# A change to a kernel

A Trainium2 kernel in raw Bass. Each change is traced through the code before it is run; then its result is given, and at the end why.

## The inputs

From the reference program:

~~~python
D_MODEL = 1024
BATCH = 1
SEQ = 512
DEPTH = 1
HEAD_DIM = 64
ATTN_SCALE = HEAD_DIM ** -0.5
QBLK = 128
A_HEADS = 8
A_LATENT = 128
IDX_HEADS = 8
IDX_DIM = 64
IDX_SCALE = (IDX_HEADS * IDX_DIM) ** -0.5
TOPK_MAX = 256
B_HEADS = 4
C_GROUPS = ((128, 1), (512, 4), (2048, 16))
C_HEADS_PER_GROUP = 4
C_HEADS = C_HEADS_PER_GROUP * len(C_GROUPS)
N_BUCKETS = 32
MAX_DISTANCE = 2048
N_BIAS_HEADS = A_HEADS + B_HEADS + C_HEADS
D_FF = -(-8 * D_MODEL // (3 * 256)) * 256
N_BRANCH = 3
IN_SPLITS = (A_HEADS * HEAD_DIM, A_LATENT, IDX_HEADS * IDX_DIM, IDX_DIM, IDX_HEADS,
             B_HEADS * 2 * HEAD_DIM, B_HEADS * 2 * HEAD_DIM, B_HEADS * 2 * HEAD_DIM,
             C_HEADS * HEAD_DIM, C_HEADS * HEAD_DIM, C_HEADS * HEAD_DIM,
             D_MODEL, D_MODEL, D_MODEL)
IN_WIDTH = sum(IN_SPLITS)
EPS = 1e-6
kernel_name = 'hybrid_dsa_diff_dilated_gated_block'
_drawn_inputs = setup_inputs
def setup_inputs(seed: int = 0) -> dict:
    key = jax.random.key(seed)
    ks = jax.random.split(key, 24)
    f32 = jnp.float32
    nrm = lambda k, shape, s: jax.random.normal(k, shape, f32) * s
    gain = lambda k, shape: 1.0 + 0.02 * jax.random.normal(k, shape, f32)
    L, D = DEPTH, D_MODEL
    return {
        'x': nrm(ks[0], (BATCH, SEQ, D), 1.0),
        'c': nrm(ks[1], (BATCH, D), 1.0),
        'w_ada': nrm(ks[2], (L, D, 6 * D), D ** -0.5),
        'b_ada': nrm(ks[3], (L, 6 * D), 0.02),
        'g_norm1': gain(ks[4], (L, D)),
        'w_in': nrm(ks[5], (L, D, IN_WIDTH), D ** -0.5),
        'w_uk': nrm(ks[6], (L, A_HEADS, HEAD_DIM, A_LATENT), HEAD_DIM ** -0.5),
        'w_uv': nrm(ks[7], (L, A_HEADS, A_LATENT, HEAD_DIM), A_LATENT ** -0.5),
        'g_kv': gain(ks[8], (L, A_LATENT)),
        'lam_q1': nrm(ks[9], (L, HEAD_DIM), 0.1),
        'lam_k1': nrm(ks[10], (L, HEAD_DIM), 0.1),
        'lam_q2': nrm(ks[11], (L, HEAD_DIM), 0.1),
        'lam_k2': nrm(ks[12], (L, HEAD_DIM), 0.1),
        'g_subln': gain(ks[13], (L, 2 * HEAD_DIM)),
        'w_branch_a': nrm(ks[14], (L, A_HEADS * HEAD_DIM, D), (A_HEADS * HEAD_DIM) ** -0.5),
        'w_branch_b': nrm(ks[15], (L, B_HEADS * 2 * HEAD_DIM, D), (B_HEADS * 2 * HEAD_DIM) ** -0.5),
        'w_branch_c': nrm(ks[16], (L, C_HEADS_PER_GROUP * HEAD_DIM, D), (C_HEADS_PER_GROUP * HEAD_DIM) ** -0.5),
        'w_out': nrm(ks[17], (L, D, D), D ** -0.5),
        'g_norm2': gain(ks[18], (L, D)),
        'w_gate_up': nrm(ks[19], (L, D, 2 * D_FF), D ** -0.5),
        'w_down': nrm(ks[20], (L, D_FF, D), D_FF ** -0.5),
        'rel_bias': nrm(ks[21], (N_BUCKETS, N_BIAS_HEADS), 0.5),
        'g_final': gain(ks[22], (D,)),
    }
def setup_inputs(seed=0):
    import zlib
    import numpy as np
    out = dict(_drawn_inputs(seed))
    spreads = {}
    factors = {'g_norm1': 4.097,
     'g_kv': 8.0,
     'lam_q1': 22.987,
     'lam_k1': 34.566,
     'lam_k2': 40.128,
     'g_subln': 28.778,
     'g_norm2': 4.641,
     'g_final': 8.138,
     'lam_q2': 8.0}
    for name, (base, spread) in spreads.items():
        noise = np.random.default_rng([zlib.crc32(name.encode()), seed]).standard_normal(out[name].shape)
        drawn = base * np.exp(spread * noise) if base else spread * noise
        out[name] = __import__('jax').numpy.asarray(drawn.astype(out[name].dtype))
    for name, factor in factors.items():
        out[name] = (out[name] * factor).astype(out[name].dtype)
    return out
~~~

## The kernel

This version passes the check below. Parts that the changes do not touch are left out, as marked.

~~~python
from contextlib import ExitStack
import concourse.bass as bass
from concourse import mybir
F32 = mybir.dt.float32
F32R = mybir.dt.float32r
ALU = mybir.AluOpType
ACT = mybir.ActivationFunctionType
P = 128
D = 1024
S = 512
KT = D // P
NBLK = S // P
DH = 64
A_H, B_H, C_H = 8, 4, 4
DFF = 2816
FT = DFF // P
CW = 256
TOPK = 128
ROUNDS = TOPK // 8
EPS = 1e-6
ATTN_SCALE = DH ** -0.5
IDX_SCALE = (8 * 64) ** -0.5
LAM_INIT = 0.8 - 0.6
BIG = 1e30
UNSEEN = -3.0e38
TAKEN = -3.4e38
COL_AQ, COL_AKV, COL_IQ, COL_IKW = 0, 512, 640, 1152
COL_BQ, COL_BK, COL_BV = 1224, 1736, 2248
COL_CQ, COL_CK, COL_CV = 2760, 3528, 4296
COL_Z = 5064
W_AB, W_C0, W_C1 = 640, 384, 256
ROW_AB, ROW_C0, ROW_C1, ROW_C2, ROW_W = 0, 640, 1024, 1280, 1536
CH_A, CH_CQK, CH_CV, CH_BQK, CH_BV, CH_Z, CH_OUT, CH_GU, CH_DN, CH_END = 0, 6, 12, 14, 18, 20, 44, 48, 70, 82
TL_A, TL_CQK, TL_CV, TL_BQK, TL_BV, TL_ATT = 0, 14, 26, 34, 42, 50
MIX_C1, MIX_A, MIX_B, N_MIX = 16, 32, 64, 80
N_STEP = 88
STEP_OC = 44
NL_RING, NLB_RING = 4, 7
def transposed_upto(v):
    return min(v - 3 if v < MIX_B else v - 2, N_MIX - 1)
def multiplied_upto(v):
    return min((v - 3 if v < MIX_B else v - 2) - 1, N_MIX - 1)
def transposes_at(v):
    return range(max(transposed_upto(v - 1) + 1, 0), transposed_upto(v) + 1)
def products_at(v):
    return range(max(multiplied_upto(v - 1) + 1, 0), multiplied_upto(v) + 1)
def subs_of(v):
    return [v] if v < MIX_B else [MIX_B + 2 * (v - MIX_B), MIX_B + 2 * (v - MIX_B) + 1]
def mix_of(k):
    return k if k < MIX_B else MIX_B + (k - MIX_B) // 2
def blk_of(v):
    return v // 4 if v < MIX_A else v % 4
def width_of(v):
    if v < MIX_C1:
        return P if v < 4 else 2 * P
    if v < MIX_A:
        return 2 * P
    return P * (v % 4 + 1)
def qlat_at(v):
    return (v - 30) // 4 if 30 <= v < 62 and (v - 30) % 4 == 0 else None
def uv_after(p):
    return (p - 36) // 4 if 36 <= p <= 64 and p % 4 == 0 else None
def ob_at(v):
    return (v - 73) // 4 if 73 <= v <= 85 and (v - 73) % 4 == 0 else None
# ... lines 65 to 77 left out
ATT_TILE = attention_tiles()
TL_Z = TL_ATT + len(ATT_TILE)
TL_OUT = TL_Z + 48
TL_GU = TL_OUT + 8
TL_DN = TL_GU + 44
assert TL_Z % 2 == 0
def use(n, i=0, per=0):
    assert per % 2 == 0
    return n % 2, n // 2 + (per // 2) * i
def hybrid_block(nc, a, out):
    ctx = ExitStack()
    def place(name, at_kb, shape, dt=F32):
        return nc.alloc_sbuf_tensor_at(name, shape, dt, offset=16512 + int(at_kb * 1024))
    def sem(name):
        return ctx.enter_context(nc.semaphore(name))
    with ctx:
        h_hi = place("h_hi", 0, [P, KT, S], F32R)
# ... lines 95 to 102 left out
        R = 84.5
        x_nat = place("x_nat", R + 33, [P, NBLK, D])
        junk = [place(f"junk{b}", R + 49 + 4 * b, [P, D]) for b in range(2)]
        prow = place("prow", R + 57, [P, P])
# ... lines 107 to 109 left out
        lamv = place("lamv", R + 71.5, [P, 4, DH])
        lamj = place("lamj", R + 73, [P, 2, DH])
        x_T = place("x_T", R + 0, [P, KT, S])
        ada1 = [place(f"ada1_{k}", (0, 8, 16, 24, 48, 56, 64, 72)[k], [P, 2 * D]) for k in range(KT)]
        ada1_sum = place("ada1_sum", R + 103, [P, 2 * D])
        aq_T = place("aq_T", R + 0, [P, 4, S])
        kv_T = place("kv_T", R + 8, [P, S])
        kv_nat = place("kv_nat", R + 10, [P, NBLK, P])
# ... lines 118 to 172 left out
        def col(n):
            taken[0] += n
            assert taken[0] <= 768
            return cst[:, taken[0] - n:taken[0]]
        pcol = col(81)
        b_ada, g_n1, g_n2, g_fin, c_col, g_sub = (pcol[:, 0:48], pcol[:, 48:56], pcol[:, 56:64], pcol[:, 64:72],
                                                  pcol[:, 72:80], pcol[:, 80:81])
        c_exp, c_act, mod, amp1, amp2 = col(8), col(8), col(48), col(8), col(8)
        shift1, scale1, gate1, shift2, scale2, gate2 = (mod[:, 8 * j:8 * j + 8] for j in range(6))
        g_sub_s = col(1)
        ms_x, rs_x, ms_kv, rs_kv, ms_n, rs_n = (col(4) for _ in range(6))
# ... lines 184 to 188 left out
        lam_s, lam_e, neg_lam = col(2), col(2), col(1)
        def bank(name):
            return ctx.enter_context(nc.psum_tensor(name, [P, S], F32))
# ... lines 192 to 196 left out
        rows_ab = nc.dram_tensor("rows_ab", [A_H + B_H, P, W_AB], F32, kind="Internal").ap()
        rows_c0 = nc.dram_tensor("rows_c0", [C_H, P, W_C0], F32, kind="Internal").ap()
        rows_c1 = nc.dram_tensor("rows_c1", [C_H, P, W_C1], F32, kind="Internal").ap()
        rows_c2 = nc.dram_tensor("rows_c2", [C_H, P, W_C1], F32, kind="Internal").ap()
        far_dram = nc.dram_tensor("far_rows", [S, CW + 8], F32, kind="Internal").ap()
# ... lines 202 to 206 left out
        vec_in = sem("vec_in")
        x_in = [sem("x_in0"), sem("x_in1")]
        oh_in = sem("oh_in")
        small_in = sem("small_in")
        ada1_in = [sem(f"ada1_in{k}") for k in range(KT)]
        ada1_added = sem("ada1_added")
        ada2_in = [sem("ada2_in0"), sem("ada2_in1")]
        ada2_added = sem("ada2_added")
        mod_made = sem("mod_made")
# ... lines 216 to 225 left out
        lam_dot = sem("lam_dot")
# ... lines 227 to 230 left out
        x_sq = sem("x_sq")
        pow_in = sem("pow_in")
        pow_out = sem("pow_out")
        x_scaled = sem("x_scaled")
        xt_made = sem("xt_made")
        xt_read = [sem("xt_read_act"), sem("xt_read_dve")]
        h_tmp_made = sem("h_tmp_made")
        h_hi_made = sem("h_hi_made")
        h_ready = sem("h_ready")
# ... lines 240 to 298 left out
        def wait_tile_made(eng, t, i=0, per=0):
            b, k = use(t, i, per)
            eng.wait_ge(tile_made[b], k + 1)
        def xt_bank(kt):
            return [s_ps[0], s_ps[1], t_ps[0], t_ps[1]][kt % 4]
        def wait_tile_out(eng, t):
            b, k = use(t)
            eng.wait_ge(tile_out[b], k + 1)
        def nl_of(k):
            if k < MIX_B:
                return nl[k % NL_RING], (k - NL_RING if k >= NL_RING else None)
            j = k - MIX_B
            b = (nlb + nl)[j % NLB_RING]
            if j < 3:
                return b, None
            return b, (MIX_B - 7 + j if j < 7 else mix_of(k - NLB_RING))
        def table_of(v):
            w = width_of(v)
            if v < MIX_C1:
                return tab_near[:, v % 4, 2 * P - w:2 * P]
            if v < MIX_A:
                return tab_far[:, v % 4, :]
            return tab[(v // 4) % 2][:, S - w:S]
        w_in = a["w_in"][0]
        def cols(c0, n):
            return w_in[:, c0:c0 + n].rearrange("(k p) n -> p k n", p=P)
        @block.sync
        def _(sp):
            n_loaded = [0, 0]
            def load(n, parts):
                s, k = use(n)
                if k:
                    sp.wait_ge(w_split[s], k)
                for kt, c0, src in parts:
                    sp.dma_start(w_raw[s][:, 0:kt, c0:c0 + src.shape[2]], src).then_inc(w_loaded[s], 16)
                    n_loaded[s] += 1
            for b in range(2):
                sp.dma_start(x_nat[:, 2 * b:2 * b + 2, :],
                             a["x"][0, 2 * b * P:2 * (b + 1) * P].rearrange("(b p) d -> p b d", p=P)) \
                    .then_inc(x_in[b], 16)
            for k in range(KT):
                sp.dma_start(ada1[k][:], a["w_ada"][0][k * P:(k + 1) * P, 0:2 * D]).then_inc(ada1_in[k], 16)
            load(0, [(KT, 0, cols(COL_IQ, CW))])
            load(1, [(KT, 0, cols(COL_IQ + CW, CW))])
            load(2, [(KT, 0, cols(COL_AKV, P)), (KT, P, cols(COL_IKW, 72))])
# ... lines 344 to 368 left out
            def toeplitz(rows, first, n_rows, w):
                pitch = rows.shape[2]
                dims = [[pitch - 1, P]] + ([[P * pitch, n_rows]] if n_rows > 1 else []) + [[1, w]]
                return bass.AP(tensor=rows.tensor, offset=first * P * pitch + P - 1, ap=dims)
# ... lines 373 to 389 left out
            with sp.Fori(0, 4) as i:
                def load_z(j, src, kt=KT):
                    s, k = use(CH_Z + j, i, 6)
                    sp.wait_ge(w_split[s], k)
                    if j == 1:
                        sp.sem_inc(z_step, 1)
                        sp.wait_ge(ob_scaled, B_H)
                    sp.dma_start(w_raw[s][:, 0:kt, :], src.rearrange("(k p) n -> p k n", p=P)) \
                        .then_inc(w_loaded[s], 16)
                def load_ada_z(j):
                    if j < 2:
                        sp.wait_ge(mod_made, i + 1)
                    else:
                        sp.wait_ge(ada2_added, 8 * i + 2 * (j - 1))
                    sp.dma_start(ada2[j % 2][:], a["w_ada"][0][2 * j * P:2 * (j + 1) * P, bass.ds(i * D + 2 * D, D)]
                                 .rearrange("(k p) n -> p k n", p=P)).then_inc(ada2_in[j % 2], 16)
# ... lines 406 to 414 left out
                load_z(5, a["w_branch_c"][0][:, bass.ds(i * CW, CW)], 2)
            def load_main(n, src):
                s, k = use(n)
                sp.wait_ge(w_split[s], k)
                sp.dma_start(w_raw[s][:, 0:src.shape[0] // P, :], src.rearrange("(k p) n -> p k n", p=P)) \
                    .then_inc(w_loaded[s], 16)
# ... lines 421 to 442 left out
        def _(pool):
# ... lines 444 to 452 left out
            for j, n in enumerate(("lam_q1", "lam_k1", "lam_q2", "lam_k2")):
                pool.dma_start(lamv[:, j, :], a[n].to_broadcast([P, DH])).then_inc(small_in, 16)
            pool.dma_start(gkv[:], a["g_kv"].to_broadcast([P, P])).then_inc(small_in, 16)
            pool.wait_ge(pool_seq, 2)
            pool.affine_select(out=seen[:], in_=seen[:], compare_op=ALU.is_ge, fill=UNSEEN, base=S - P,
                               pattern=[[-1, S]], channel_multiplier=1).then_inc(seen_made, 1)
            def power(n, dst, src, w):
                pool.wait_ge(pow_in, n)
                pool.tensor_tensor(dst, src, half[:, 0:w], ALU.pow).then_inc(pow_out, 1)
# ... lines 462 to 464 left out
            def mask_table(v):
                h, i = divmod(v - MIX_A, 4)
                if i == 0:
                    return
                w = width_of(v)
                off = P * i * (i + 1) // 2 - P
                pool.wait_ge(tab_in[h % 2], 16 * (h // 2 + 1))
                pool.wait_ge(mask_ready, 1)
                pool.wait_ge(shifted, max(v - 1, MIX_A))
                pool.tensor_tensor(tm[v % 2][:, 0:w], table_of(v), score[:, off:off + w], ALU.add) \
                    .then_inc(masked, 1)
# ... lines 476 to 491 left out
            def add_squares(m, total, src, made):
                pool.wait_ge(made, m + 1)
                n = 2 + 2 * (total + m)
                if m:
                    pool.tensor_tensor(sq_t[:], src, src, ALU.mult).then_inc(pool_seq, 1)
                    pool.wait_ge(pool_seq, n + 1)
                    pool.tensor_tensor(sq_acc[:], sq_acc[:], sq_t[:], ALU.add).then_inc(pool_seq, 1)
                else:
                    pool.tensor_tensor(sq_acc[:], src, src, ALU.mult).then_inc(pool_seq, 2)
                pool.wait_ge(pool_seq, n + 2)
# ... lines 502 to 510 left out
        def _(pe):
            def chunk_ready(n, i=0, per=0):
                s, k = use(n, i, per)
                pe.wait_ge(w_split[s], k + 1)
                return s
            def tile_start(t, i=0, per=0):
                b, k = use(t, i, per)
                if t >= 2:
                    pe.wait_ge(tile_out[b], k)
                return b
# ... lines 521 to 534 left out
            def project_values(n, t, strided):
                s = chunk_ready(n)
                for r in range(NBLK):
# ... lines 538 to 547 left out
                    mm.then_inc(tile_made[b], 1)
            def project_two(n, t, i=0, per=0, tper=0, mw=(P, P), x=(h_hi, h_lo), kts=straight, ready=None):
                s = chunk_ready(n, i, per)
                for m in range(2):
                    project(s, t + m, *x, kts, m * P, mw[m], i, tper, ready=None if m else ready)
            def mod_columns(sums, n, m0, i=0):
                for m in range(n):
                    mm = pe.matmul(mod_ps[:, bass.ds(m0 + m + 8 * i, 1)], sums[:, m * P:(m + 1) * P], ones[:, 0:1],
                                   start=True, stop=True)
                mm.then_inc(mod_made, 1)
            pe.wait_ge(vec_in, 16 * 6)
            pe.wait_ge(consts, 4)
            pe.transpose(s_ps[0][:, 0:81], prow[0:81, :], ident[0:81, 0:81]).then_inc(pe0, 1)
            pe.wait_ge(oh_in, 32)
            for j in range(3):
                pe.matmul([t_ps[0], t_ps[1], s_ps[1]][j][0:24, :], relb[:, :], onehot[:, j * S:(j + 1) * S],
                          start=True, stop=True).then_inc(pe0, 1)
            pe.wait_ge(x_scaled, NBLK)
            pe.wait_ge(brow_out, 3)
            for kt in range(KT):
                if kt >= 4:
                    pe.wait_ge(xt_read[kt % 2], kt // 2 - 1)
                for r in range(NBLK):
                    mm = pe.transpose(xt_bank(kt)[:, r * P:(r + 1) * P], x_nat[:, r, kt * P:(kt + 1) * P], ident[:])
                mm.then_inc(xt_made, 1)
            pe.wait_ge(ada1_added, KT)
            mod_columns(ada1_sum, 16, 0)
            project_two(0, 0, ready=h_ready)
            project_two(1, 2)
            project_two(2, 4, mw=(P, 72))
# ... lines 578 to 611 left out
            def near(t, h):
                return cqk[DH * (h % 2):DH * (h % 2) + DH, t + h // 2, :]
# ... lines 614 to 684 left out
            def latent_queries(h):
                b = tile_start(ATT_TILE["qlat", h])
                if h == 0:
                    pe.wait_ge(wu_in, 32)
                d0 = DH * (h % 2)
                pe.matmul(tile_ps[b][:], w_uk[d0:d0 + DH, h // 2, :], aq_T[d0:d0 + DH, h // 2, :],
                          start=True, stop=True).then_inc(tile_made[b], 1)
            def up_values(h):
                b = tile_start(ATT_TILE["uv", h])
                pe.wait_ge(olat_in, h + 1)
                pe.matmul(tile_ps[b][0:DH, :], w_uv[:, h, :], olat[:], start=True, stop=True) \
                    .then_inc(tile_made[b], 1)
            def transpose_c(t):
                b = tile_start(ATT_TILE["oc", t])
                pe.wait_ge(oc_mixed, 1)
                for r in range(NBLK):
                    mm = pe.transpose(tile_ps[b][:, r * P:(r + 1) * P], o_near[:, r, t * P:(t + 1) * P], ident[:])
                mm.then_inc(tile_made[b], 1)
            def transpose_b(h):
                b = tile_start(ATT_TILE["ob", h])
                pe.wait_ge(ob_scaled, h + 1)
                for r in range(NBLK):
                    mm = pe.transpose(tile_ps[b][:, r * P:(r + 1) * P], olat[:, r * P:(r + 1) * P], ident[:])
                mm.then_inc(tile_made[b], 1)
# ... lines 709 to 754 left out
            def sum_squares(n):
                pe.wait_ge(squared, n)
                for r in range(NBLK):
                    mm = pe.matmul(t_ps[0][:, r:r + 1], sq_acc[:, r * P:(r + 1) * P], ones[:, 0:1],
                                   start=True, stop=True)
                mm.then_inc(ssq_made, 1)
# ... lines 761 to 792 left out
        def _(act):
            def make_hi(n, t_before, i=0, per=0, tper=0, used=None, kt=KT):
                s, k = use(n, i, per)
                act.wait_ge(w_loaded[s], (k + 1) * 16 + (16 if s == 0 and n >= 2 else 0))
                if used is not None:
                    act.wait_ge(dn_used, used)
                elif t_before is not None:
                    wait_tile_made(act, t_before, i, tper)
                nc.scalar.activation(w_hi[s][:, 0:kt, :], w_raw[s][:, 0:kt, :], ACT.Copy).then_inc(w_hi_made[s], 1)
            def evacuate(t, dst, scale=1.0, i=0, per=0, width=S, parts=P):
                wait_tile_made(act, t, i, per)
                b = t % 2
                nc.scalar.activation(dst, tile_ps[b][0:parts, 0:width], ACT.Copy, scale=scale) \
                    .then_inc(tile_out[b], 1)
            for r0, n, src in ((72, 8, a["c"][0]), (48, 8, a["g_norm1"][0]), (0, 48, a["b_ada"][0]),
                               (56, 8, a["g_norm2"][0]), (64, 8, a["g_final"]), (80, 1, a["g_subln"][0])):
                act.dma_start(prow[r0:r0 + n, :], src.rearrange("(r n) -> r n", n=P)).then_inc(vec_in, 16)
            act.wait_ge(cols_ready, 1)
            act.activation(c_exp, c_col, ACT.Exp, scale=-1.0).then_inc(c_exp_made, 1)
            for b in range(NBLK):
                if b % 2 == 0:
                    act.wait_ge(x_in[b // 2], 16)
                if b >= 2:
                    act.wait_ge(x_sq, b - 1)
                act.activation(junk[b % 2][:], x_nat[:, b, :], ACT.Square, scale=D ** -0.5,
                               accum_out=ms_x[:, b:b + 1]).then_inc(x_sq, 1)
            for j, ps in enumerate((t_ps[0], t_ps[1], s_ps[1])):
                act.wait_ge(pe0, j + 2)
                act.activation(brow[:, j * S:(j + 1) * S], ps[0:24, :], ACT.Copy).then_inc(brow_out, 1)
            act.wait_ge(brow_out, 3)
            for rows, r0, c0 in ((rows_c0, A_H + B_H, ROW_C0), (rows_c1, A_H + B_H + C_H, ROW_C1),
                                 (rows_c2, A_H + B_H + 2 * C_H, ROW_C2), (rows_ab, 0, ROW_AB)):
                n, _, w = rows.shape
                act.dma_start(rows, brow[r0:r0 + n, c0:c0 + w].unsqueeze(1).to_broadcast([n, P, w])) \
                    .then_inc(rows_stored, 16)
            for kt in range(0, KT, 2):
                act.wait_ge(xt_made, kt + 1)
                act.activation(x_T[:, kt, :], xt_bank(kt)[:], ACT.Copy).then_inc(xt_read[0], 1)
            act.wait_ge(lam_dot, 1)
            act.activation(lam_e, lam_s, ACT.Exp).then_inc(lam_exped, 1)
            for kt in range(KT):
                act.wait_ge(h_tmp_made, kt + 1)
                act.activation(h_hi[:, kt, :], x_T[:, kt, :], ACT.Copy).then_inc(h_hi_made, 1)
                if kt == 3:
                    make_hi(0, None)
            make_hi(1, None)
            for t in (0, 1):
                evacuate(t, iq_T[:, t, :])
            make_hi(2, 1)
# ... lines 842 to 847 left out
            act.activation(ik_T[DH:P, :], tile_ps[1][0:DH, :], ACT.Copy)
            act.activation(iw_T[64:72, :], tile_ps[1][64:72, :], ACT.Copy, scale=IDX_SCALE).then_inc(tile_out[1], 1)
            make_hi(4, 5)
            for t in (6, 7):
# ... lines 852 to 856 left out
            for b in range(NBLK):
                act.activation(junk[0][:, b * P:(b + 1) * P], t_ps[0][:, b * P:(b + 1) * P], ACT.Square, scale=P ** -0.5,
                               accum_out=ms_kv[:, b:b + 1]).then_inc(kv_sq, 1)
            make_hi(6, 9)
            act.wait_ge(rows_stored, 16 * 4)
# ... lines 862 to 890 left out
            def exponentials(k):
                act.wait_ge(shifted, k + 1)
                b = nl_of(k)[0][:, 0:width_of(mix_of(k))]
                act.activation(b, b, ACT.Exp, bias=negmax[:, k:k + 1], scale=-1.0,
                               accum_out=expsum[:, k:k + 1]).then_inc(exped, 1)
            def copy_transposed(v):
                w = width_of(v)
                act.wait_ge(transposed, v + 1)
                if v >= 2:
                    u = v - 2
                    if u % 4 == 3:
                        act.wait_ge(o_made[u // 4 % 2], u // 4 // 2 + 1)
                    else:
                        act.wait_ge(pt_used, u + 1 - (u + 1) // 4)
                act.activation(pt[v % 2][:, 0:w], t_ps[v % 2][:, 0:w], ACT.Copy).then_inc(pt_ready, 1)
            def split_hi(name, dst, parts=P, scale=1.0):
                t = ATT_TILE[name]
                wait_tile_made(act, t)
                act.activation(dst, tile_ps[t % 2][0:parts, :], ACT.Copy, scale=scale).then_inc(att_hi, 1)
# ... lines 910 to 950 left out
                def gates(j, dst, after):
                    for m in range(2):
                        b, k = use(TL_Z + after + m, i, 12)
                        act.wait_ge(tile_out[b], k + 1)
                        t = TL_Z + 2 * j + m
                        wait_tile_made(act, t, i, 12)
                        act.activation(dst[:, m, :], tile_ps[t % 2][:], ACT.Sigmoid).then_inc(tile_out[t % 2], 1)
# ... lines 958 to 976 left out
            for kt in range(KT):
# ... lines 978 to 980 left out
                for dst in (n_u[kt % 2][:], h_hi[:, kt, :]):
                    act.activation(dst, n_t[:, kt, :], ACT.Identity, bias=shift2[:, kt:kt + 1],
                                   scale=amp2[:, kt:kt + 1]).then_inc(h2_hi_made, 1)
            with act.Fori(0, 11) as i:
                make_hi(CH_GU + 1, TL_GU - 1, i, 2, 4)
# ... lines 986 to 991 left out
                for m in range(2):
                    b, k = use(TL_GU + 2 + m, i, 4)
                    act.wait_ge(tile_out[b], k + 1)
                    act.activation(f_hi[:, bass.ds(2 * i + m, 1), :], f_t[:, m, :], ACT.Copy).then_inc(f_hi_made, 1)
            for m in range(4):
                for c in range(3):
# ... lines 998 to 1005 left out
                for half_ in range(2):
                    t = 2 * m + half_
                    act.wait_ge(x2_made, t + 1)
                    act.activation(x2g[:, t, :], x1[:, t, :], ACT.Copy, scale=g_fin[:, t:t + 1]).then_inc(x2g_made, 1)
            act.wait_ge(pow_out, 8)
            for b in range(NBLK):
                act.wait_ge(ot_made, 2 * b + 1)
                act.activation(o_nat[:, b, 0:512], [s_ps[0], s_ps[1]][b % 2][:], ACT.Copy,
                               scale=rs_n[:, b:b + 1]).then_inc(o_done[0], 1)
        @block.vector
        def _(dve):
            steps = [0]
            def link(ins):
                steps[0] += 1
                ins.then_inc(dve_seq, 1)
                dve.wait_ge(dve_seq, steps[0])
            def make_lo(n, i=0, per=0, kt=KT):
                s, k = use(n, i, per)
                dve.wait_ge(w_hi_made[s], k + 1)
                dve.tensor_tensor(w_lo[s][:, 0:kt, :], w_raw[s][:, 0:kt, :], w_hi[s][:, 0:kt, :].bitcast(F32),
                                  ALU.subtract) \
                    .then_inc(w_split[s], 1)
# ... lines 1028 to 1031 left out
            link(dve.tensor_scalar(c_exp, c_exp, 1.0, None, ALU.add))
            link(dve.reciprocal(c_exp, c_exp))
            link(dve.tensor_tensor(c_act, c_exp, c_col, ALU.mult))
            dve.wait_ge(x_sq, NBLK)
            dve.tensor_scalar(ms_x, ms_x, EPS, None, ALU.add).then_inc(pow_in, 1)
            dve.wait_ge(small_in, 16 * 5)
            for j in range(2):
                ins = dve.tensor_tensor_reduce(out=lamj[:, j, :], in0=lamv[:, 2 * j, :], in1=lamv[:, 2 * j + 1, :],
                                               scale=1.0, scalar=0.0, op0=ALU.mult, op1=ALU.add,
                                               accum_out=lam_s[:, j:j + 1])
            ins.then_inc(lam_dot, 1)
            dve.tensor_scalar(g_sub_s, g_sub, 1.0 - LAM_INIT, None, ALU.mult)
            dve.wait_ge(pow_out, 1)
            for b in range(NBLK):
                dve.tensor_scalar(x_nat[:, b, :], x_nat[:, b, :], rs_x[:, b:b + 1], None, ALU.mult) \
                    .then_inc(x_scaled, 1)
            for kt in range(1, KT, 2):
                dve.wait_ge(xt_made, kt + 1)
                dve.tensor_copy(x_T[:, kt, :], xt_bank(kt)[:]).then_inc(xt_read[1], 1)
            for k in range(KT):
                dve.wait_ge(ada1_in[k], 16)
                if k:
                    dve.wait_ge(ada1_added, k)
                    dve.scalar_tensor_tensor(out=ada1_sum[:], in0=ada1[k][:], scalar=c_act[:, k:k + 1],
                                             in1=ada1_sum[:], op0=ALU.mult, op1=ALU.add).then_inc(ada1_added, 1)
                else:
                    dve.tensor_scalar(ada1_sum[:], ada1[0][:], c_act[:, 0:1], None, ALU.mult).then_inc(ada1_added, 1)
            dve.wait_ge(mod_made, 1)
            link(dve.tensor_tensor(mod[:, 0:16], mod_ps[:, 0:16], b_ada[:, 0:16], ALU.add))
            link(dve.scalar_tensor_tensor(out=amp1, in0=scale1, scalar=1.0, in1=g_n1, op0=ALU.add, op1=ALU.mult))
            dve.wait_ge(xt_read[0], KT // 2)
            dve.wait_ge(xt_read[1], KT // 2)
            for kt in range(KT + 1):
                if kt < KT:
                    dve.tensor_scalar(x_T[:, kt, :], x_T[:, kt, :], amp1[:, kt:kt + 1], shift1[:, kt:kt + 1],
                                      ALU.mult, ALU.add).then_inc(h_tmp_made, 1)
                if kt:
                    k = kt - 1
                    dve.wait_ge(h_hi_made, k + 1)
                    dve.tensor_tensor(h_lo[:, k, :], x_T[:, k, :], h_hi[:, k, :].bitcast(F32), ALU.subtract) \
                        .then_inc(h_ready, 1)
                if kt == 4:
                    make_lo(0)
            dve.wait_ge(lam_exped, 1)
            link(dve.tensor_tensor(neg_lam, lam_e[:, 1:2], lam_e[:, 0:1], ALU.subtract))
            dve.tensor_scalar(neg_lam, neg_lam, -LAM_INIT, None, ALU.add)
            for n in range(1, 6):
                make_lo(n)
            dve.wait_ge(akv_t, 2)
            dve.tensor_copy(i_w, t_ps[1][:, 0:32])
            dve.wait_ge(kv_sq, NBLK)
            dve.tensor_scalar(ms_kv, ms_kv, EPS, None, ALU.add).then_inc(pow_in, 1)
            dve.wait_ge(pow_out, 2)
            for b in range(NBLK):
                ins = dve.scalar_tensor_tensor(out=kv_nat[:, b, :], in0=t_ps[0][:, b * P:(b + 1) * P],
                                               scalar=rs_kv[:, b:b + 1], in1=gkv[:], op0=ALU.mult, op1=ALU.mult)
            ins.then_inc(kv_norm, 1)
            make_lo(6)
            dve.wait_ge(kvt_made, 1)
# ... lines 1091 to 1168 left out
            def split_lo(n, name, dst, hi, parts=P, scale=None):
                t = ATT_TILE[name]
                dve.wait_ge(att_hi, n + 1)
                src = tile_ps[t % 2][0:parts, :]
                if scale is None:
                    dve.tensor_tensor(dst, src, hi.bitcast(F32), ALU.subtract).then_inc(tile_out[t % 2], 1)
                else:
                    dve.scalar_tensor_tensor(out=dst, in0=src, scalar=scale, in1=hi.bitcast(F32), op0=ALU.mult,
                                             op1=ALU.subtract).then_inc(tile_out[t % 2], 1)
            n_split = 0
            for v in range(N_STEP):
# ... lines 1180 to 1212 left out
                def by_head(x):
                    return x.rearrange("p (b h) -> p b h", h=4)
# ... lines 1215 to 1221 left out
                if v == 43:
# ... lines 1223 to 1236 left out
                    link(ins)
                    dve.tensor_tensor(o_near[:], o_near[:], o_far[:, :, 0:CW], ALU.add).then_inc(oc_mixed, 1)
                h = (v - 71) // 4
                if v >= 71 and (v - 71) % 4 == 0 and h < B_H:
                    dve.wait_ge(ob_sq, 4 * h + 4)
                    cols4 = ms_b[:, 4 * h:4 * h + 4]
                    dve.tensor_scalar(cols4, cols4, EPS, None, ALU.add).then_inc(pow_in, 1)
                h = (v - 72) // 4
                if v >= 72 and (v - 72) % 4 == 0 and h < B_H:
                    g = MIX_B // 4 + h
                    dve.wait_ge(pow_out, 3 + h)
                    if h == 0:
                        wait_tile_made(dve, ATT_TILE["uv", A_H - 1])
                    else:
                        wait_tile_made(dve, ATT_TILE["ob", h - 1])
                    for i in range(NBLK):
                        ins = dve.tensor_scalar(olat[:, i * P:(i + 1) * P], o_ps[g % 2][:, i * P:(i + 1) * P],
                                                rs_b[:, 4 * h + i:4 * h + i + 1], None, ALU.mult)
                    ins.then_inc(ob_scaled, 1)
                for p in products_at(v - 1):
                    if uv_after(p) is not None:
# ... lines 1258 to 1272 left out
            with dve.Fori(0, 4) as i:
                def product(t, dst, gate):
                    wait_tile_made(dve, TL_Z + t, i, 12)
                    dve.tensor_tensor(dst, tile_ps[t % 2][:], gate, ALU.mult).then_inc(tile_out[t % 2], 1)
                def gate_ready(t):
                    b, k = use(TL_Z + t, i, 12)
                    dve.wait_ge(tile_out[b], k + 1)
                def add_ada2(j):
                    b = j % 2
                    dve.wait_ge(ada2_in[b], 16 * (j // 2 + 1) + 32 * i)
                    for k in range(2 * j, 2 * j + 2):
                        if k:
                            dve.wait_ge(ada2_added, 8 * i + k)
                            dve.scalar_tensor_tensor(out=ada2_sum[:], in0=ada2[b][:, k % 2, :],
                                                     scalar=c_act[:, k:k + 1], in1=ada2_sum[:], op0=ALU.mult,
                                                     op1=ALU.add).then_inc(ada2_added, 1)
                        else:
                            dve.wait_ge(mod_made, i + 1)
                            dve.tensor_scalar(ada2_sum[:], ada2[b][:, 0, :], c_act[:, 0:1], None, ALU.mult) \
                                .then_inc(ada2_added, 1)
                make_lo(CH_Z + 1, i, 6, kt=4)
# ... lines 1294 to 1304 left out
                for m in range(2):
                    gate_ready(6 + m)
                    dve.tensor_tensor(mg[:, m, :], mg[:, m, :], gate_t[:, m, :], ALU.add).then_inc(gate_seq, 1)
                make_lo(CH_Z + 5, i, 6, kt=2)
                add_ada2(2)
# ... lines 1310 to 1315 left out
                for m in range(2):
                    gate_ready(10 + m)
                    dve.tensor_tensor(mg[:, m, :], mg[:, m, :], gate_t[:, m, :], ALU.add).then_inc(merged, 1)
                for m in range(2):
                    dve.wait_ge(mg_hi_made, 2 * i + m + 1)
                    dve.tensor_tensor(mg_lo[:, bass.ds(2 * i + m, 1), :], mg[:, m, :],
                                      mg_hi[:, bass.ds(2 * i + m, 1), :].bitcast(F32), ALU.subtract) \
                        .then_inc(mg_split, 1)
            dve.wait_ge(mod_made, 5)
            link(dve.tensor_tensor(mod[:, 16:48], mod_ps[:, 16:48], b_ada[:, 16:48], ALU.add))
            dve.scalar_tensor_tensor(out=amp2, in0=scale2, scalar=1.0, in1=g_n2, op0=ALU.add, op1=ALU.mult) \
                .then_inc(mod2_ready, 1)
            for m in range(KT):
# ... lines 1329 to 1331 left out
                wait_tile_out(dve, TL_OUT + m)
                dve.tensor_tensor(x1[:, m, :], s_ps[m % 2][:], y_t[m % 2][:], ALU.add).then_inc(x1_made, 1)
            def mean_square(n):
                dve.wait_ge(ssq_made, n)
                dve.tensor_scalar(ms_n, t_ps[0][:, 0:4], 1.0 / D, EPS, ALU.mult, ALU.add).then_inc(pow_in, 1)
            mean_square(1)
            dve.wait_ge(pow_out, 7)
            for b in range(NBLK):
                ins = dve.tensor_scalar(diag[:, b, :], ident[:], rs_n[:, b:b + 1], None, ALU.mult)
            ins.then_inc(diag_made, 1)
            dve.wait_ge(rstd_made, 1)
            for kt in range(KT + 2):
# ... lines 1344 to 1364 left out
            for m in range(4):
# ... lines 1366 to 1368 left out
                for half_ in range(2):
                    t = 2 * m + half_
                    wait_tile_out(dve, TL_DN + t)
                    dve.tensor_tensor(x1[:, t, :], x1[:, t, :], yd_t[half_][:], ALU.add).then_inc(x2_made, 1)
            mean_square(2)
            dve.wait_ge(pow_out, 8)
            for b in range(NBLK):
                dve.wait_ge(ot_made, 2 * b + 2)
                dve.tensor_scalar(o_nat[:, b, 512:1024], [o_ps[0], o_ps[1]][b % 2][:], rs_n[:, b:b + 1], None,
                                  ALU.mult).then_inc(o_done[1], 1)
_INS = ["x", "c", "w_ada", "b_ada", "g_norm1", "w_in", "w_uk", "w_uv", "g_kv", "lam_q1", "lam_k1", "lam_q2", "lam_k2",
# ... lines 1380 to 1384 left out
    def bucket(dist):
        n = np.maximum(dist, 0)
        nf = np.maximum(n, 1).astype(np.float32)
        large = 16 + (np.log(nf / np.float32(16)) / np.float32(math.log(2048 / 16)) * np.float32(16)).astype(np.int32)
        return np.where(n < 16, n, np.minimum(large, 31))
    hot = np.zeros((33, ROW_W), np.float32)
    def fill(c0, dist, seen, step=1):
        for j, (d, ok) in enumerate(zip(dist, seen)):
            hot[bucket(d * step) if ok else 32, c0 + j] = -1.0 if ok else BIG
# ... lines 1394 to 1401 left out
def kernel(**inputs):
# ... lines 1403 to 1408 left out
    for name in _INS + ["bucket_onehot"]:
        x = bias_onehot() if name == "bucket_onehot" else _np.ascontiguousarray(inputs[name])
        arrays[f"in_{name}_dram"] = x
        args[name] = nc.dram_tensor(f"in_{name}_dram", x.shape, _mybir.dt.from_np(x.dtype), kind="ExternalInput").ap()
    out = nc.dram_tensor("out_0_dram", (1, S, D), F32, kind="ExternalOutput").ap()
# ... lines 1414 to 1417 left out
~~~

## The check

Each version is built for the chip and then run in the instruction-level simulator with its race detector on. The run must end, and the outputs must be finite and agree with the reference within bounds. A version can fail by a data race, a semaphore race, a deadlock, NaN or inf, wrong values, a read of memory that it has not written, or a refusal by the build. The simulator fills memory that was never written with NaN and refuses most reads of bytes that still belong to an earlier tile.

## Change 1, to the kernel above

~~~diff
--- before.py
+++ after.py
@@ -110,8 +110,9 @@
         lamv = place("lamv", R + 71.5, [P, 4, DH])
         lamj = place("lamj", R + 73, [P, 2, DH])
         x_T = place("x_T", R + 0, [P, KT, S])
-        ada1 = [place(f"ada1_{k}", (0, 8, 16, 24, 48, 56, 64, 72)[k], [P, 2 * D]) for k in range(KT)]
-        ada1_sum = place("ada1_sum", R + 103, [P, 2 * D])
+        ada1_at = [[4 * k for k in range(8)], [R + 16 + 4 * k for k in range(4)] + [R + 75 + 4 * k for k in range(4)]]
+        ada1 = [[place(f"ada1_{g}_{k}", ada1_at[g][k], [P, D]) for k in range(KT)] for g in range(2)]
+        ada1_sum = [place(f"ada1_sum{g}", R + 103 + 4 * g, [P, D]) for g in range(2)]
         aq_T = place("aq_T", R + 0, [P, 4, S])
         kv_T = place("kv_T", R + 8, [P, S])
         kv_nat = place("kv_nat", R + 10, [P, NBLK, P])
@@ -208,7 +209,7 @@
         x_in = [sem("x_in0"), sem("x_in1")]
         oh_in = sem("oh_in")
         small_in = sem("small_in")
-        ada1_in = [sem(f"ada1_in{k}") for k in range(KT)]
+        ada1_in = [[sem(f"ada1_in{g}_{k}") for k in range(KT)] for g in range(2)]
         ada1_added = sem("ada1_added")
         ada2_in = [sem("ada2_in0"), sem("ada2_in1")]
         ada2_added = sem("ada2_added")
@@ -233,7 +234,7 @@
         pow_out = sem("pow_out")
         x_scaled = sem("x_scaled")
         xt_made = sem("xt_made")
-        xt_read = [sem("xt_read_act"), sem("xt_read_dve")]
+        xt_read = sem("xt_read")
         h_tmp_made = sem("h_tmp_made")
         h_hi_made = sem("h_hi_made")
         h_ready = sem("h_ready")
@@ -332,12 +333,17 @@
                 for kt, c0, src in parts:
                     sp.dma_start(w_raw[s][:, 0:kt, c0:c0 + src.shape[2]], src).then_inc(w_loaded[s], 16)
                     n_loaded[s] += 1
+            for r0, n, src in ((72, 8, a["c"][0]), (48, 8, a["g_norm1"][0]), (0, 48, a["b_ada"][0]),
+                               (56, 8, a["g_norm2"][0]), (64, 8, a["g_final"]), (80, 1, a["g_subln"][0])):
+                sp.dma_start(prow[r0:r0 + n, :], src.rearrange("(r n) -> r n", n=P)).then_inc(vec_in, 16)
             for b in range(2):
                 sp.dma_start(x_nat[:, 2 * b:2 * b + 2, :],
                              a["x"][0, 2 * b * P:2 * (b + 1) * P].rearrange("(b p) d -> p b d", p=P)) \
                     .then_inc(x_in[b], 16)
-            for k in range(KT):
-                sp.dma_start(ada1[k][:], a["w_ada"][0][k * P:(k + 1) * P, 0:2 * D]).then_inc(ada1_in[k], 16)
+            for g in range(2):
+                for k in range(KT):
+                    sp.dma_start(ada1[g][k][:], a["w_ada"][0][k * P:(k + 1) * P, g * D:(g + 1) * D]) \
+                        .then_inc(ada1_in[g][k], 16)
             load(0, [(KT, 0, cols(COL_IQ, CW))])
             load(1, [(KT, 0, cols(COL_IQ + CW, CW))])
             load(2, [(KT, 0, cols(COL_AKV, P)), (KT, P, cols(COL_IKW, 72))])
@@ -398,7 +404,7 @@
                         .then_inc(w_loaded[s], 16)
                 def load_ada_z(j):
                     if j < 2:
-                        sp.wait_ge(mod_made, i + 1)
+                        sp.wait_ge(mod_made, i + 2)
                     else:
                         sp.wait_ge(ada2_added, 8 * i + 2 * (j - 1))
                     sp.dma_start(ada2[j % 2][:], a["w_ada"][0][2 * j * P:2 * (j + 1) * P, bass.ds(i * D + 2 * D, D)]
@@ -566,12 +572,13 @@
             pe.wait_ge(brow_out, 3)
             for kt in range(KT):
                 if kt >= 4:
-                    pe.wait_ge(xt_read[kt % 2], kt // 2 - 1)
+                    pe.wait_ge(xt_read, kt - 3)
                 for r in range(NBLK):
                     mm = pe.transpose(xt_bank(kt)[:, r * P:(r + 1) * P], x_nat[:, r, kt * P:(kt + 1) * P], ident[:])
                 mm.then_inc(xt_made, 1)
-            pe.wait_ge(ada1_added, KT)
-            mod_columns(ada1_sum, 16, 0)
+            for g in range(2):
+                pe.wait_ge(ada1_added, KT * (g + 1))
+                mod_columns(ada1_sum[g], 8, 8 * g)
             project_two(0, 0, ready=h_ready)
             project_two(1, 2)
             project_two(2, 4, mw=(P, 72))
@@ -804,9 +811,6 @@
                 b = t % 2
                 nc.scalar.activation(dst, tile_ps[b][0:parts, 0:width], ACT.Copy, scale=scale) \
                     .then_inc(tile_out[b], 1)
-            for r0, n, src in ((72, 8, a["c"][0]), (48, 8, a["g_norm1"][0]), (0, 48, a["b_ada"][0]),
-                               (56, 8, a["g_norm2"][0]), (64, 8, a["g_final"]), (80, 1, a["g_subln"][0])):
-                act.dma_start(prow[r0:r0 + n, :], src.rearrange("(r n) -> r n", n=P)).then_inc(vec_in, 16)
             act.wait_ge(cols_ready, 1)
             act.activation(c_exp, c_col, ACT.Exp, scale=-1.0).then_inc(c_exp_made, 1)
             for b in range(NBLK):
@@ -816,25 +820,27 @@
                     act.wait_ge(x_sq, b - 1)
                 act.activation(junk[b % 2][:], x_nat[:, b, :], ACT.Square, scale=D ** -0.5,
                                accum_out=ms_x[:, b:b + 1]).then_inc(x_sq, 1)
+            act.wait_ge(pow_out, 1)
+            for b in range(NBLK):
+                act.activation(x_nat[:, b, :], x_nat[:, b, :], ACT.Copy, scale=rs_x[:, b:b + 1]).then_inc(x_scaled, 1)
             for j, ps in enumerate((t_ps[0], t_ps[1], s_ps[1])):
                 act.wait_ge(pe0, j + 2)
                 act.activation(brow[:, j * S:(j + 1) * S], ps[0:24, :], ACT.Copy).then_inc(brow_out, 1)
+            for kt in range(KT):
+                act.wait_ge(xt_made, kt + 1)
+                act.activation(x_T[:, kt, :], xt_bank(kt)[:], ACT.Copy).then_inc(xt_read, 1)
+            make_hi(0, None)
+            for kt in range(KT):
+                act.wait_ge(h_tmp_made, kt + 1)
+                act.activation(h_hi[:, kt, :], x_T[:, kt, :], ACT.Copy).then_inc(h_hi_made, 1)
             act.wait_ge(brow_out, 3)
             for rows, r0, c0 in ((rows_c0, A_H + B_H, ROW_C0), (rows_c1, A_H + B_H + C_H, ROW_C1),
                                  (rows_c2, A_H + B_H + 2 * C_H, ROW_C2), (rows_ab, 0, ROW_AB)):
                 n, _, w = rows.shape
                 act.dma_start(rows, brow[r0:r0 + n, c0:c0 + w].unsqueeze(1).to_broadcast([n, P, w])) \
                     .then_inc(rows_stored, 16)
-            for kt in range(0, KT, 2):
-                act.wait_ge(xt_made, kt + 1)
-                act.activation(x_T[:, kt, :], xt_bank(kt)[:], ACT.Copy).then_inc(xt_read[0], 1)
             act.wait_ge(lam_dot, 1)
             act.activation(lam_e, lam_s, ACT.Exp).then_inc(lam_exped, 1)
-            for kt in range(KT):
-                act.wait_ge(h_tmp_made, kt + 1)
-                act.activation(h_hi[:, kt, :], x_T[:, kt, :], ACT.Copy).then_inc(h_hi_made, 1)
-                if kt == 3:
-                    make_hi(0, None)
             make_hi(1, None)
             for t in (0, 1):
                 evacuate(t, iq_T[:, t, :])
@@ -1032,35 +1038,25 @@
             link(dve.tensor_scalar(c_exp, c_exp, 1.0, None, ALU.add))
             link(dve.reciprocal(c_exp, c_exp))
             link(dve.tensor_tensor(c_act, c_exp, c_col, ALU.mult))
-            dve.wait_ge(x_sq, NBLK)
-            dve.tensor_scalar(ms_x, ms_x, EPS, None, ALU.add).then_inc(pow_in, 1)
-            dve.wait_ge(small_in, 16 * 5)
-            for j in range(2):
-                ins = dve.tensor_tensor_reduce(out=lamj[:, j, :], in0=lamv[:, 2 * j, :], in1=lamv[:, 2 * j + 1, :],
-                                               scale=1.0, scalar=0.0, op0=ALU.mult, op1=ALU.add,
-                                               accum_out=lam_s[:, j:j + 1])
-            ins.then_inc(lam_dot, 1)
-            dve.tensor_scalar(g_sub_s, g_sub, 1.0 - LAM_INIT, None, ALU.mult)
-            dve.wait_ge(pow_out, 1)
-            for b in range(NBLK):
-                dve.tensor_scalar(x_nat[:, b, :], x_nat[:, b, :], rs_x[:, b:b + 1], None, ALU.mult) \
-                    .then_inc(x_scaled, 1)
-            for kt in range(1, KT, 2):
-                dve.wait_ge(xt_made, kt + 1)
-                dve.tensor_copy(x_T[:, kt, :], xt_bank(kt)[:]).then_inc(xt_read[1], 1)
-            for k in range(KT):
-                dve.wait_ge(ada1_in[k], 16)
-                if k:
-                    dve.wait_ge(ada1_added, k)
-                    dve.scalar_tensor_tensor(out=ada1_sum[:], in0=ada1[k][:], scalar=c_act[:, k:k + 1],
-                                             in1=ada1_sum[:], op0=ALU.mult, op1=ALU.add).then_inc(ada1_added, 1)
-                else:
-                    dve.tensor_scalar(ada1_sum[:], ada1[0][:], c_act[:, 0:1], None, ALU.mult).then_inc(ada1_added, 1)
-            dve.wait_ge(mod_made, 1)
+            for g in range(2):
+                for k in range(KT):
+                    n = KT * g + k
+                    dve.wait_ge(ada1_in[g][k], 16)
+                    if k:
+                        dve.wait_ge(ada1_added, n)
+                        dve.scalar_tensor_tensor(out=ada1_sum[g][:], in0=ada1[g][k][:], scalar=c_act[:, k:k + 1],
+                                                 in1=ada1_sum[g][:], op0=ALU.mult, op1=ALU.add).then_inc(ada1_added, 1)
+                    else:
+                        dve.tensor_scalar(ada1_sum[g][:], ada1[g][0][:], c_act[:, 0:1], None, ALU.mult) \
+                            .then_inc(ada1_added, 1)
+                    if n == 1:
+                        dve.wait_ge(x_sq, NBLK)
+                        dve.tensor_scalar(ms_x, ms_x, EPS, None, ALU.add).then_inc(pow_in, 1)
+            make_lo(0)
+            dve.wait_ge(mod_made, 2)
             link(dve.tensor_tensor(mod[:, 0:16], mod_ps[:, 0:16], b_ada[:, 0:16], ALU.add))
             link(dve.scalar_tensor_tensor(out=amp1, in0=scale1, scalar=1.0, in1=g_n1, op0=ALU.add, op1=ALU.mult))
-            dve.wait_ge(xt_read[0], KT // 2)
-            dve.wait_ge(xt_read[1], KT // 2)
+            dve.wait_ge(xt_read, KT)
             for kt in range(KT + 1):
                 if kt < KT:
                     dve.tensor_scalar(x_T[:, kt, :], x_T[:, kt, :], amp1[:, kt:kt + 1], shift1[:, kt:kt + 1],
@@ -1070,12 +1066,18 @@
                     dve.wait_ge(h_hi_made, k + 1)
                     dve.tensor_tensor(h_lo[:, k, :], x_T[:, k, :], h_hi[:, k, :].bitcast(F32), ALU.subtract) \
                         .then_inc(h_ready, 1)
-                if kt == 4:
-                    make_lo(0)
+            make_lo(1)
+            dve.wait_ge(small_in, 16 * 5)
+            for j in range(2):
+                ins = dve.tensor_tensor_reduce(out=lamj[:, j, :], in0=lamv[:, 2 * j, :], in1=lamv[:, 2 * j + 1, :],
+                                               scale=1.0, scalar=0.0, op0=ALU.mult, op1=ALU.add,
+                                               accum_out=lam_s[:, j:j + 1])
+            ins.then_inc(lam_dot, 1)
+            dve.tensor_scalar(g_sub_s, g_sub, 1.0 - LAM_INIT, None, ALU.mult)
             dve.wait_ge(lam_exped, 1)
             link(dve.tensor_tensor(neg_lam, lam_e[:, 1:2], lam_e[:, 0:1], ALU.subtract))
             dve.tensor_scalar(neg_lam, neg_lam, -LAM_INIT, None, ALU.add)
-            for n in range(1, 6):
+            for n in range(2, 6):
                 make_lo(n)
             dve.wait_ge(akv_t, 2)
             dve.tensor_copy(i_w, t_ps[1][:, 0:32])
@@ -1287,7 +1289,7 @@
                                                      scalar=c_act[:, k:k + 1], in1=ada2_sum[:], op0=ALU.mult,
                                                      op1=ALU.add).then_inc(ada2_added, 1)
                         else:
-                            dve.wait_ge(mod_made, i + 1)
+                            dve.wait_ge(mod_made, i + 2)
                             dve.tensor_scalar(ada2_sum[:], ada2[b][:, 0, :], c_act[:, 0:1], None, ALU.mult) \
                                 .then_inc(ada2_added, 1)
                 make_lo(CH_Z + 1, i, 6, kt=4)
@@ -1321,7 +1323,7 @@
                     dve.tensor_tensor(mg_lo[:, bass.ds(2 * i + m, 1), :], mg[:, m, :],
                                       mg_hi[:, bass.ds(2 * i + m, 1), :].bitcast(F32), ALU.subtract) \
                         .then_inc(mg_split, 1)
-            dve.wait_ge(mod_made, 5)
+            dve.wait_ge(mod_made, 6)
             link(dve.tensor_tensor(mod[:, 16:48], mod_ps[:, 16:48], b_ada[:, 16:48], ALU.add))
             dve.scalar_tensor_tensor(out=amp2, in0=scale2, scalar=1.0, in1=g_n2, op0=ALU.add, op1=ALU.mult) \
                 .then_inc(mod2_ready, 1)
~~~

### Trace

**Step 1, the hunks.**
1. `ada1` becomes 2 x 8 tiles `[P, D]` of 4 KiB: group 0 at 0..32, group 1 at R+16..R+32 and R+75..R+91. `ada1_sum` becomes two tiles at R+103 and R+107.
2. `ada1_in` grows to 16 semaphores.
3. `xt_read` becomes one semaphore.
4. SP takes over the `prow` DMAs and loads `ada1` in column halves.
5. `load_ada_z` waits `mod_made` at `i + 2`.
6. PE waits `xt_read` at `kt - 3` and calls `mod_columns` twice into `mod_ps`.
7. ACT loses the `prow` DMAs, gains the `x_nat` scaling and all eight `x_T` copies, calls `make_hi(0)` before the `h_hi` loop, and stores rows after that loop.
8. DVE does the `ada1` sums first with `ms_x` inside at n == 1, then `make_lo(0)`, the `h` loop, `make_lo(1)`, and only then the lambda products.
9. The late DVE waits on `mod_made` become `i + 2` and 6.

**Step 2, space.** Group 0 tiles sit at 0, 4, ..., 28 and end at 32. Group 1 ends at 84.5+32 = 116.5 and 84.5+91 = 175.5. The sums cover R+103..R+111, exactly the bytes of the old single 8 KiB tile, so the top does not move. Group 1 clears `x_T` (R+0..R+16), `x_nat` (R+33..R+49), `junk` (R+49..R+57), `lamv` (R+71.5..R+72.5) and `lamj` (R+73..R+73.5). Other tenants of R+16..R+32 and R+75..R+91 are placed in omitted lines. That cannot be settled here.

**Step 3, reuse of 0..32.** `h_hi` lies at 0..16. Could ACT write it while DVE still reads `ada1[0]`? ACT waits `h_tmp_made`, which DVE raises only after `dve.wait_ge(mod_made, 2)`. PE raises the second `mod_made` only after `ada1_added` reaches 16. All reads of both groups are complete by then.

**Step 4, loads and sums.** Each `ada1_in[g][k]` gets one DMA and one wait for 16. For n = 0, DVE writes `ada1_sum[0]`; n = 1 waits `ada1_added` 1; n = 8 starts `ada1_sum[1]`, a fresh tile; n = 15 waits 15. PE waits 8, then 16. Every read-modify-write has its semaphore wait, which the Trainium skill names as a cure for a same-engine read after write on VectorE. The scalar `c_act` is finished by `link`.

**Step 5, `mod_ps`.** The first call writes columns 0..7 and the second 8..15, one increment each. Each matmul stands alone with `start=True`; the Trainium skill says that clearing the written bits leaves data in place, so the second call does not erase the first eight columns. DVE reads 0:16 after 2. In the later loop, the counts before iteration i are 2+i instead of 1+i; `i + 2` and the final 2+4 = 6 match.

**Step 6, x path.** ACT raises `x_sq` to 4. DVE at n == 1 waits 4 and raises `pow_in`; Pool answers with `pow_out` 1; ACT then scales `x_nat`. Its Square reads are complete through that chain. The old `x_scaled` also ordered DVE's read of the pcol transpose in `s_ps[0]` before PE's reuse. ACT now follows `cols_ready` and, through `pow_in`, later DVE work, so the order is retained as far as the printed lines show. The copying lines themselves are omitted.

**Step 7, transposes.** kt = 4 waits `xt_read` 1, the copy of kt 0 out of the same bank; kt = 7 waits 4, the copy of kt 3. ACT's copies run in order on a strict FIFO. DVE waits for 8 before it changes `x_T`. PE waits `brow_out` 3, and ACT makes those copies before its `xt_made` waits, so no cycle appears here.

**Step 8, `make_lo(0)`.** DVE waits `w_hi_made[0]` at 1. ACT's `make_hi(0, None)` follows the x_T copies, which need PE's transposes, which need `x_scaled` and `brow_out`. None of these needs DVE work after the `ada1` loop. It completes.

**Step 9, the `h` loop.** DVE raises `h_tmp_made` 1, then 2 before it waits `h_hi_made` 1; in the middle, at kt = 4, it raises 5 and waits 4; at kt = 8 it waits 8. ACT answers each. Both engines leave this loop.

**Step 10, `make_lo(1)`.** Which ACT instruction satisfies it? `use(1)` gives s = 1, k = 0, so DVE executes `dve.wait_ge(w_hi_made[s], k + 1)`, that is `w_hi_made[1] >= 1`. The first odd chunk made is `make_hi(1, None)`. ACT's queue after the `h_hi` loop reads: `act.wait_ge(brow_out, 3)`, four row DMAs, `act.wait_ge(lam_dot, 1)`, the `lam_e` activation, then `make_hi(1, None)`. No earlier odd `make_hi` stands in the printed ACT stream, which is complete from the `cols_ready` wait to this point.

The only printed `lam_dot` increment is `ins.then_inc(lam_dot, 1)` on DVE. After the change it stands below `make_lo(1)`, behind `small_in`. In the old order it came before the `x_nat` scaling, well ahead of any weight chunk.

DVE therefore stands at `w_hi_made[1] >= 1` with value 0, while ACT stands at `lam_dot >= 1` with value 0. Each increment lies later in the other's in-order stream. The cycle does not depend on timing.

**Step 11, the others.** PE can finish chunk 0, then `project_two(1, 2)` waits `w_split[1]`, which the blocked `make_lo(1)` would raise. SP's load of chunk 3 into slot 1 waits the same count. Neither can free the pair. The moved `prow` DMAs total six increments of 16, matching `vec_in` 96. Seven net extra semaphores give no visible shortage.

**Step 12, weighing.** The DVE and ACT cycle is certain on every schedule. The competing risk is an unseen tenant under the group 1 tiles, which could be reported earlier as a race, but nothing printed shows one. The forecast is a deadlock between `make_lo(1)` and `act.wait_ge(lam_dot, 1)`.

Verdict before the run: it deadlocks (chance of passing: 2 in 100).

### Result

The version deadlocked.

~~~text
DeadlockException: Deadlock detected!
simulate(): machine quiescent with 22 timeline(s) still parked — deadlock:
  core 0 I-193: parked on SemWait { wait: SyncWait { sync_type: semaphore, id: 105, ant_name: Some("w_split1"), wait_mode: sem_ge_imm, wait_value: Some(1), wait_reg: None }, receive_overhead_ns: 0 }
  core 0 I-4134: parked on SemWait { wait: SyncWait { sync_type: semaphore, id: 146, ant_name: Some("lam_dot"), wait_mode: sem_ge_imm, wait_value: Some(1), wait_reg: None }, receive_overhead_ns: 8 }
  core 0 I-464: parked on SemWait { wait: SyncWait { sync_type: semaphore, id: 152, ant_name: Some("pow_in"), wait_mode: sem_ge_imm, wait_value: Some(2), wait_reg: None }, receive_overhead_ns: 35 }
  core 0 I-5358: parked on SemWait { wait: SyncWait { sync_type: semaphore, id: 103, ant_name: Some("w_hi_made1"), wait_mode: sem_ge_imm, wait_value: Some(1), wait_reg: None }, receive_overhead_ns: 7 }
[cut]
~~~

## Trying a fix

Step 10 found this fault: the message's `w_hi_made1` >= 1 is `make_lo(1)` on DVE, `lam_dot` >= 1 is ACT's wait, and `w_split1` and `pow_in` >= 2 follow. A repair must raise `lam_dot` before `make_lo(1)`; moving that call keeps ACT's order. The message is cut.

~~~diff
--- before.py
+++ after.py
@@ -1067,5 +1067,4 @@
                     dve.tensor_tensor(h_lo[:, k, :], x_T[:, k, :], h_hi[:, k, :].bitcast(F32), ALU.subtract) \
                         .then_inc(h_ready, 1)
-            make_lo(1)
             dve.wait_ge(small_in, 16 * 5)
             for j in range(2):
@@ -1075,4 +1074,5 @@
             ins.then_inc(lam_dot, 1)
             dve.tensor_scalar(g_sub_s, g_sub, 1.0 - LAM_INIT, None, ALU.mult)
+            make_lo(1)
             dve.wait_ge(lam_exped, 1)
             link(dve.tensor_tensor(neg_lam, lam_e[:, 1:2], lam_e[:, 0:1], ALU.subtract))
~~~

DVE now needs only `small_in` 80 from Pool's five DMAs before it raises `lam_dot`; ACT then makes `lam_e` and `make_hi(1, None)`, which frees `make_lo(1)`. Chunks 0 to 5 are still split once each, in order, and no count or byte moves. The remaining risk is a fault that the deadlock hid: an unseen tenant under the group 1 tiles, or a left-out `mod_made` count. A pass is more likely than not. Chance of passing: 80 in 100.

The patched version passed the check.

The run confirms that the moved `make_lo(1)` ends the deadlock and that the check finds no second fault behind it; the patched version was not run on a chip. It cures the fault and gives up `make_lo(1)` directly after the `h` loop: it now follows the `small_in` wait and the lambda products. "A repair must raise `lam_dot` before `make_lo(1)`" is too strong: `make_hi(1, None)` above `act.wait_ge(lam_dot, 1)` also breaks the cycle.

## Why change 1 failed

The deciding rule comes from the code: each wait precedes, in its own engine's stream, the increment that the other needs. In the kernel before the change, DVE raised `lam_dot` before any `make_lo`, which protected the same ACT order. The Trainium skill's hang page lists an unsatisfiable set of semaphore waits as a cause of hangs, so a chip would hang too (not run).

The trace in hindsight. The forecast was right, and step 10 decided it. Step 11 placed both PE and SP at `w_split[1]`; the printed part of the message shows one wait for that count, without its engine. Steps 2, 6 and 12 left the tenants under the group 1 tiles and the pcol copy to omitted lines. The patched version keeps those placements and that order, so within the simulator neither produced a reported race.

To carry over. When an increment comes to stand below a wait in one engine's stream, find the increment that meets that wait and check that it does not depend, directly or through further engines, on the increment that now stands below.
